# A change to a kernel

A Trainium2 kernel in Tile for eight cores. Each change is traced through the code before it is run; then its result is given, and at the end why.

## The inputs

From the reference program:

~~~python
D_MODEL = 1024
BATCH = 1
SEQ = 2048
DEPTH = 1
CONV_WIDTH = D_MODEL // 2
CONV_K = 3
RWKV_WIDTH = D_MODEL - CONV_WIDTH
HEAD_SIZE = 64
RWKV_HEADS = RWKV_WIDTH // HEAD_SIZE
D_DECAY_LORA = 64
D_AAA_LORA = 64
D_GATE_LORA = 128
D_FF = -(-8 * D_MODEL // (3 * 256)) * 256
N_MOD = 6
DEEPNORM_ALPHA = (2.0 * DEPTH) ** 0.25
DEEPNORM_BETA = (8.0 * DEPTH) ** -0.25
LN_EPS = 1e-5
GN_EPS = 64e-5
N_CONV_COLS = 3 * CONV_WIDTH
N_SHIFT_COLS = 3 * RWKV_WIDTH + D_DECAY_LORA + D_AAA_LORA + D_GATE_LORA
N_IN_COLS = N_CONV_COLS + N_SHIFT_COLS
kernel_name = "hymba_conv_rwkv7_deepnorm_adaln"
_drawn_inputs = setup_float32
def setup_float32(seed: int = 0) -> dict:
    key = jax.random.key(0)
    ks = jax.random.split(key, 24)
    def nrm(k, shape, scale):
        return jax.random.normal(k, shape, jnp.float32) * scale
    L, D = DEPTH, D_MODEL
    return {
        "x": nrm(ks[0], (BATCH, SEQ, D), 1.0),
        "c": nrm(ks[1], (BATCH, D), 1.0),
        "w_mod": nrm(ks[2], (L, D, N_MOD * D), 0.1 * D ** -0.5),
        "b_mod": nrm(ks[3], (L, N_MOD * D), 0.02),
        "w_in": nrm(ks[4], (L, D, N_IN_COLS), D ** -0.5),
        "conv_w": nrm(ks[5], (L, CONV_K, CONV_WIDTH), CONV_K ** -0.5),
        "mu_shift": jax.random.uniform(ks[6], (L, N_SHIFT_COLS), jnp.float32),
        "w0": jax.random.uniform(ks[7], (L, RWKV_WIDTH), jnp.float32, -5.0, -1.0),
        "w_decay_up": nrm(ks[8], (L, D_DECAY_LORA, RWKV_WIDTH), 0.1 * D_DECAY_LORA ** -0.5),
        "a0": nrm(ks[9], (L, RWKV_WIDTH), 0.1),
        "a_up": nrm(ks[10], (L, D_AAA_LORA, RWKV_WIDTH), 0.1 * D_AAA_LORA ** -0.5),
        "g_up": nrm(ks[11], (L, D_GATE_LORA, RWKV_WIDTH), D_GATE_LORA ** -0.5),
        "k_k": 0.85 + nrm(ks[12], (L, RWKV_WIDTH), 0.02),
        "k_a": 1.0 + nrm(ks[13], (L, RWKV_WIDTH), 0.02),
        "r_k": nrm(ks[14], (L, RWKV_HEADS, HEAD_SIZE), 0.1),
        "lnx_g": 1.0 + nrm(ks[15], (L, RWKV_WIDTH), 0.02),
        "lnx_b": nrm(ks[16], (L, RWKV_WIDTH), 0.02),
        "w_out": nrm(ks[17], (L, D, D), DEEPNORM_BETA * D ** -0.5),
        "ln1_g": 1.0 + nrm(ks[18], (L, D), 0.02),
        "ln1_b": nrm(ks[19], (L, D), 0.02),
        "w_ffn_in": nrm(ks[20], (L, D, 2 * D_FF), D ** -0.5),
        "w_ffn_out": nrm(ks[21], (L, D_FF, D), DEEPNORM_BETA * D_FF ** -0.5),
        "ln2_g": 1.0 + nrm(ks[22], (L, D), 0.02),
        "ln2_b": nrm(ks[23], (L, D), 0.02),
    }
def setup_float32(seed=0):
    import zlib
    import numpy as np
    out = dict(_drawn_inputs(seed))
    spreads = {}
    factors = {'w_decay_up': 8.0,
     'a0': 7.069,
     'a_up': 7.212,
     'k_k': 32.986,
     'k_a': 8.0,
     'lnx_g': 23.344,
     'lnx_b': 24.348,
     'ln1_g': 2.793,
     'ln1_b': 2.72,
     'ln2_g': 7.95,
     'ln2_b': 8.219}
    for name, (base, spread) in spreads.items():
        noise = np.random.default_rng([zlib.crc32(name.encode()), seed]).standard_normal(out[name].shape)
        drawn = base * np.exp(spread * noise) if base else spread * noise
        out[name] = __import__('jax').numpy.asarray(drawn.astype(out[name].dtype))
    for name, factor in factors.items():
        out[name] = (out[name] * factor).astype(out[name].dtype)
    return out
def setup_inputs():
    return {k: jnp.asarray(v).astype(jnp.bfloat16) for k, v in setup_float32(0).items()}
~~~

## The kernel

This version passes the check below. Parts that the changes do not touch are left out, as marked.

~~~python
import numpy as np
import ml_dtypes
import concourse.bass as bass
import concourse.tile as tile
from concourse import mybir
from concourse.kernels.custom_comms.mesh import tile_mesh_allgather_device
F = mybir.ActivationFunctionType
A = mybir.AluOpType
BF = mybir.dt.bfloat16
F32 = mybir.dt.float32
U8 = mybir.dt.uint8
X = mybir.AxisListType.X
RG = [list(range(8))]
NB = 2
P = 128
ALPHA = 2.0 ** 0.25
LN_EPS = 1e-5
GN_EPS = 64e-5
CDEC = float(np.exp(-0.5))
# ... lines 20 to 29 stand in the diff
    c = {}
    c["ident"] = np.eye(P, dtype=bf)
    lt = (p[:, None] < p[None, :]).astype(np.float32)
    le = (p[:, None] <= p[None, :]).astype(np.float32)
    c["mask4"] = np.concatenate([-lt, le, -lt, le], 1).astype(bf)
# ... lines 35 to 55 left out
class _K:
    def __init__(self, tc, ins, outs):
        self.tc, self.nc, self.ins, self.out = tc, tc.nc, ins, outs[0]
        self.last = {}
    def mm(self, key, ps, lhsT, rhs, start, stop, skip=False):
        nc, tc = self.nc, self.tc
        i = nc.tensor.matmul(ps, lhsT=lhsT, rhs=rhs, start=start, stop=stop, skip_group_check=skip)
        self._chain(key, i)
        return i
    def tr(self, key, ps, in_):
        n = in_.shape[0]
        i = self.nc.tensor.transpose(ps, in_, self.ident[0:n, 0:n])
        self._chain(key, i)
        return i
# ... lines 70 to 77 left out
    def ps(self, tag="a", dt=F32):
        pool = {"a": self.psA, "f": self.psF, "t": self.psT}[tag]
        return pool.tile([P, 512 if dt == F32 else 1024], dt, name="ps_" + tag, tag=tag)
    def slot(self, shape):
        return self.s1.tile(shape, BF, name="slot", tag="slot", bufs=self.NS)
    def load_ffn(self):
        nc, ins = self.nc, self.ins
        wfi = ins["w_ffn_in"][0, :, :].rearrange("(k p) f -> p k f", p=P)
        wfo = ins["w_ffn_out"][0, :, :].rearrange("(k p) f -> p k f", p=P)
        wg, wo = [], []
        for g in range(6):
            n4 = 4 if g < 5 else 2
# ... lines 90 to 100 left out
    def setup(self):
        nc, ins, s1 = self.nc, self.ins, self.s1
        self.cst = {}
        for k, v in _consts().items():
# ... lines 105 to 107 left out
            t = s1.tile(list(v.shape), d, name="c_" + k)
            self.cst[k] = t
        cs = _consts()
        def ld(k):
# ... lines 112 to 118 stand in the diff
        def prow(name, ap, nr, w=P):
            nonlocal n
# ... lines 121 to 134 stand in the diff
        prow("cw", ins["conv_w"][0, :, :].rearrange("k (t p) -> (k t) p", p=P), 12)
# ... lines 136 to 156 stand in the diff
        for name, pieces in (("k", (("k", 2048, 512), ("r", 1536, 512))), ("l", (("l", 3072, 256), ("v", 2560, 512))),
                             ("c", (("cb", 0, 512), ("cc", 512, 512))), ("u", (("cu", 1024, 512),))):
            t = self.slot([P, 8, sum(q[2] for q in pieces)])
            off = 0
            for nm, c0, w in pieces:
                nc.sync.dma_start(out=t[:, :, off:off + w], in_=wi[:, :, c0:c0 + w])
# ... lines 163 to 168 stand in the diff
                self.wup = s1.tile([65, 512], BF, name="wup")
                self.aup = s1.tile([65, 512], BF, name="aup")
                self.gup = s1.tile([P, 512], BF, name="gup")
                nc.sync.dma_start(out=self.wup[0:64, :], in_=ins["w_decay_up"][0, :, :])
                nc.sync.dma_start(out=self.wup[64:65, :], in_=ins["w0"][:, :])
                nc.sync.dma_start(out=self.aup[0:64, :], in_=ins["a_up"][0, :, :])
                nc.sync.dma_start(out=self.aup[64:65, :], in_=ins["a0"][:, :])
                nc.sync.dma_start(out=self.gup[:], in_=ins["g_up"][0, :, :])
                self.mx = s1.tile([P, 7, 64], U8, name="mx")
# ... lines 178 to 184 stand in the diff
            nc.sync.dma_start(out=t[:], in_=ins[k][0, :].partition_broadcast(P))
            self.bc[k] = t
# ... lines 187 to 219 stand in the diff
        self.nc.gpsimd.tensor_tensor(out=out, in0=in_, in1=self.mhalf[:, 0:n], op=A.pow)
    def affine_evac(self, out, in_, scale, bias, i):
        if i % 2 == 0:
            self.nc.scalar.activation(out=out, in_=in_, func=F.Identity, scale=scale, bias=bias)
        else:
            self.nc.vector.tensor_scalar(out=out, in0=in_, scalar1=scale, scalar2=bias, op0=A.mult, op1=A.add)
    def halo(self):
        nc = self.nc
        hT = self.s1.tile([P, 8, 2, 17], BF, name="haloT")
        nc.vector.memset(hT[:, :, :, 0:1], 0.0)
        pt = self.ps("t", BF)
        for k in range(8):
            self.tr(pt, pt[:, k * 32:k * 32 + 32], self.xh[:, k * P:(k + 1) * P])
        for k in range(8):
            self.affine_evac(hT[:, k, :, 1:17], pt[:, k * 32:k * 32 + 32].rearrange("p (r g) -> p r g", r=2),
# ... lines 235 to 243 stand in the diff
                nc.gpsimd.tensor_tensor(out=dg[:], in0=self.ident[:].unsqueeze(1).to_broadcast([P, 4, P]),
# ... lines 245 to 265 stand in the diff
        pt = self.ps("t", BF)
        for k in range(8):
            self.tr(pt, pt[:, k * P:(k + 1) * P], self.x[b][:, k * P:(k + 1) * P])
        for k in range(8):
            self.affine_evac(hT[:, k, 2:130], pt[:, k * P:(k + 1) * P], self.sc1[:, k:k + 1], self.sh1[:, k:k + 1], k)
    def proj(self, key, ps_ap, w, c0, n, hT, t0, nt):
        for k in range(8):
            self.mm(key, ps_ap, w[:, k, c0:c0 + n], hT[:, k, t0:t0 + nt], k == 0, k == 7)
    def mixed(self, b, name, j, out, ps, n=P):
# ... lines 275 to 280 left out
    def stage_proj(self, b):
        nc, s2 = self.nc, self.s2
        S = self.st[b]
        hT = S["hT"]
        def group(items):
            ps = self.ps("a")
            for i, (name, w, c0, n, j, out) in enumerate(items):
                self.proj(ps, ps[0:n, i * 129:(i + 1) * 129], self.win[w], c0, n, hT, 1, 129)
            for i, (name, w, c0, n, j, out) in enumerate(items):
                self.mixed(b, name, j, out, ps[:, i * 129:(i + 1) * 129], n)
        for nm in "rkv":
            S[nm] = s2.tile([P, 4, P], BF, name=nm + "T")
        S["wl"] = s2.tile([64, P], BF, name="wl")
        S["al"] = s2.tile([65, P], BF, name="al")
        S["gl"] = s2.tile([P, P], BF, name="gl")
        it = lambda nm, j: (nm, nm, j * P, P, j, S[nm][:, j, :])
        lw = [("w", "l", 0, 64, 0, S["wl"][:]), ("a", "l", 64, 64, 0, S["al"][0:64, :]), ("g", "l", 128, P, 0, S["gl"][:])]
        group([it("k", 0), it("k", 1)])
        group([it("k", 2), it("k", 3)])
        group(lw)
        group([it("r", 0), it("r", 1)])
        group([it("r", 2), it("r", 3)])
        group([it("v", 0), it("v", 1)])
        group([it("v", 2), it("v", 3)])
    def stage_prep(self, b):
        nc, s2, cst = self.nc, self.s2, self.cst
        S = self.st[b]
        V = nc.vector
        fl = lambda t: t[:].rearrange("p a b -> p (a b)")
        bc = lambda ap, w=P: ap.unsqueeze(2).to_broadcast([P, 4, w])
# ... lines 311 to 316 left out
        for j in range(4):
            self.mm(zp, zp[:, j * P:(j + 1) * P], self.wup[:, j * P:(j + 1) * P], wt[:], True, True)
        ap_ = self.ps("a")
        for j in range(4):
            self.mm(ap_, ap_[:, j * P:(j + 1) * P], self.aup[:, j * P:(j + 1) * P], S["al"][:], True, True)
        lw = s2.tile([P, 4, 129], F32, name="lw", tag="fa")
# ... lines 323 to 329 stand in the diff
        nc.gpsimd.memset(lw[:, :, 0:1], 0.0)
        V.tensor_scalar(out=lw[:, :, 1:129], in0=lw[:, :, 1:129], scalar1=-CDEC / 2, scalar2=-CDEC / 2, op0=A.mult, op1=A.add)
        L = s2.tile([P, 4, 129], F32, name="L", tag="fb")
        V.tensor_tensor_scan(out=fl(L), data0=cst["m01"][:], data1=fl(lw), initial=0.0, op0=A.mult, op1=A.add)
        V.tensor_tensor(out=lw[:], in0=L[:], in1=L[:, :, MID:MID + 1].to_broadcast([P, 4, 129]), op=A.subtract)
        Ep = s2.tile([P, 4, 129], BF, name="Ep")
# ... lines 336 to 344 stand in the diff
        S["eM"], S["eC"] = eM, eC
        V.tensor_scalar(out=asg[:], in0=asg[:], scalar1=0.5, scalar2=0.5, op0=A.mult, op1=A.add)
        kkr = s2.tile([P, 4, P], BF, name="kkr")
        V.tensor_tensor(out=kkr[:], in0=k[:], in1=bc(self.col("kk", 0, 4)), op=A.mult)
        sq = s2.tile([P, 4, P], BF, name="sq")
        nc.scalar.activation(out=fl(sq), in_=fl(kkr), func=F.Square)
# ... lines 351 to 354 left out
        V.tensor_scalar_max(out=s8[:], in0=ss[:, 0:8], scalar1=1e-24)
# ... lines 356 to 358 left out
        V.tensor_copy(out=rb[:].rearrange("p (h c) -> p h c", h=8), in_=r8[:].unsqueeze(2).to_broadcast([P, 8, 64]))
        rp = self.ps("a")
        for j in range(4):
            self.mm(rp, rp[:, j * P:(j + 1) * P], rb[:, j * P:(j + 1) * P], self.ident[:], True, True)
        kkn = s2.tile([P, 4, P], BF, name="kkn")
        V.tensor_tensor(out=fl(kkn), in0=rp[:], in1=fl(kkr), op=A.mult)
        k2 = s2.tile([P, 4, P], BF, name="k2")
        for j in range(4):
# ... lines 367 to 373 stand in the diff
        V.tensor_tensor(out=AR[:, :, 1, :], in0=r[:], in1=Ep[:, :, 1:129], op=A.mult)
        V.tensor_tensor(out=BT[:], in0=kkn[:], in1=asg[:], op=A.mult)
        V.tensor_tensor(out=BT[:], in0=BT[:], in1=En[:, :, 1:129], op=A.mult)
        V.tensor_tensor(out=KT[:], in0=k2[:], in1=En[:, :, 1:129], op=A.mult)
        Be = s2.tile([P, 4, P], BF, name="Be")
# ... lines 379 to 385 stand in the diff
        for j in range(4):
# ... lines 387 to 438 stand in the diff
                self.mm(zp, zp[:, h * 64:(h + 1) * 64], Ut[:, h, :], half(Zt[:, h, :], 1), True, True)
            if l < 6:
                xp = self.ps("a")
                for h in range(8):
                    self.mm(xp, xp[:, h * 64:(h + 1) * 64], Zt[:, h, :], half(Ut[:, h, :], 0), True, True)
                nc.vector.copy_predicated(out=half4(Xt, 0), mask=mask(self.mx), data=comp4(xp[:]))
            nc.vector.copy_predicated(out=half4(Zt, 1), mask=mask(self.mz), data=comp4(zp[:]))
        S["Z"] = Zt
# ... lines 447 to 458 stand in the diff
                self.mm(wp, wp[:, h * P:(h + 1) * P], Z[:, g * 4 + h, :], AM[:, g * 4 + h, :], True, True)
            dst = WU[:, g * 4:g * 4 + 4, :].rearrange("p h c -> p (h c)")
            if g == 0:
                nc.scalar.copy(out=dst, in_=wp[:])
            else:
                nc.vector.tensor_copy(out=dst, in_=wp[:])
        S["WU"] = WU
        gp = self.ps("a")
        for h in range(8):
            j, o = h // 2, 64 * (h % 2)
            be, ke = bk[:, h * 64:(h + 1) * 64], bk[:, 512 + h * 64:512 + (h + 1) * 64]
# ... lines 470 to 476 stand in the diff
        t = s2.tile([P, 4, 64], F32, name="ght")
        dg = s2.tile([P, 4, 64], F32, name="ghd")
        nc.gpsimd.tensor_tensor(out=dg[:], in0=self.cst["ip"][:].unsqueeze(1).to_broadcast([P, 4, 64]), in1=bc(S["eC"][:]), op=A.mult)
        nc.vector.tensor_tensor(out=t[:], in0=g3[:, :, 0:64], in1=bc(S["eM"][:]), op=A.mult)
        nc.vector.tensor_tensor(out=gh[:, :, 0:64], in0=t[:], in1=dg[:], op=A.add)
# ... lines 482 to 492 stand in the diff
        nc, s2 = self.nc, self.s2
        S = self.st[b]
        g4 = S["ghA"][:].rearrange("p r (j c) -> p r j c", j=4)
        SA = self.SA
        if b == 0:
            nc.vector.memset(SA[:, 0, :, :], 0.0)
        else:
            nc.vector.tensor_copy(out=SA[:, 0, :, :], in_=SA[:, 8, :, :])
        for r in range(8):
            if b == NB - 1 and r == 7:
                continue
            if b == 0 and r == 0:
                nc.vector.tensor_copy(out=SA[:, 1, :, :], in_=g4[:, 0, :, 64:128])
                continue
            ps = self.ps("a")
            for h in range(8):
                j, o = h // 2, 64 * (h % 2)
# ... lines 510 to 516 stand in the diff
                                    in1=S["eM"][o:o + 64, :].unsqueeze(1).unsqueeze(3).to_broadcast([64, 1, 4, 64]), op=A.mult)
        S["S0"] = S0
    def stage_conv(self, b):
# ... lines 520 to 527 stand in the diff
            self.proj(ps, ps[:, 0:130], self.win["cc"], c0, P, hT, 0, 130)
            self.proj(ps, ps[:, 130:260], self.win["cu"], c0, P, hT, 0, 130)
            self.proj(ps, ps[:, 260:388], self.win["cb"], c0, P, hT, 2, 128)
            cc = s2.tile([P, 130], BF, name="cc")
            nc.scalar.copy(out=cc[:], in_=ps[:, 0:130])
            z = s2.tile([P, 130], BF, name="z")
            nc.vector.tensor_tensor(out=z[:], in0=ps[:, 130:260], in1=cc[:], op=A.mult)
            t = s2.tile([P, P], F32, name="zt")
            nc.scalar.activation(out=t[:], in_=z[:, 0:128], func=F.Copy, scale=self.col("cw", j))
            nc.vector.scalar_tensor_tensor(out=t[:], in0=z[:, 1:129], scalar=self.col("cw", 4 + j), in1=t[:], op0=A.mult, op1=A.add)
            nc.vector.scalar_tensor_tensor(out=t[:], in0=z[:, 2:130], scalar=self.col("cw", 8 + j), in1=t[:], op0=A.mult, op1=A.add)
            nc.vector.tensor_tensor(out=yT[:, j, :], in0=ps[:, 260:388], in1=t[:], op=A.mult)
    def stage_post(self, b):
# ... lines 541 to 555 stand in the diff
        gp = self.ps("f")
        self.mm(gp, gp[:], S["sg"][:], self.gup[:], True, True)
        h3 = lambda ap: ap.rearrange("p (h c) -> p h c", h=8)
        bc = lambda ap: ap.unsqueeze(2).to_broadcast([P, 8, 64])
        bon = s2.tile([P, 8], F32, name="bon")
        V.tensor_copy(out=bon[:], in_=bp[:, 0:8])
        bv = s2.tile([P, 512], BF, name="bv")
        nc.gpsimd.tensor_tensor(out=h3(bv[:]), in0=h3(vt[:]), in1=bc(bon[:]), op=A.mult)
        nc.gpsimd.tensor_tensor(out=bv[:], in0=bv[:], in1=self.bc["lnx_b"][:], op=A.add)
# ... lines 565 to 573 stand in the diff
        V.tensor_scalar(out=var[:], in0=var[:], scalar1=1.0 / 64, scalar2=GN_EPS, op0=A.mult, op1=A.add)
        self.rsqrt(var[:], var[:], 8)
        yn = s2.tile([P, 512], BF, name="yn")
        V.tensor_tensor(out=h3(yn[:]), in0=h3(yc[:]), in1=bc(var[:]), op=A.mult)
        V.tensor_tensor(out=yn[:], in0=yn[:], in1=self.bc["lnx_g"][:], op=A.mult)
        V.tensor_tensor(out=yn[:], in0=yn[:], in1=bv[:], op=A.add)
        V.tensor_tensor(out=yn[:], in0=gp[:], in1=yn[:], op=A.mult)
        pt = self.ps("t", BF)
# ... lines 582 to 584 left out
    def ln(self, u, out, tag):
        V, s2 = self.nc.vector, self.s2
        st = s2.tile([P, 2, 6], F32, name="bnst")
        for i in range(2):
            V.bn_stats(out=st[:, i, :], in_=u[:, i * 512:(i + 1) * 512])
        mv = s2.tile([P, 2], F32, name="bnmv")
        V.bn_aggr(out=mv[:], in_=st[:].rearrange("p a b -> p (a b)"))
        rs = s2.tile([P, 1], F32, name="lnrs")
        V.tensor_scalar_add(out=rs[:], in0=mv[:, 1:2], scalar1=LN_EPS)
        self.rsqrt(rs[:], rs[:], 1)
        V.tensor_scalar(out=out[:], in0=u[:], scalar1=mv[:, 0:1], scalar2=rs[:, 0:1], op0=A.subtract, op1=A.mult)
    def stage_wout(self, b):
        nc, s2 = self.nc, self.s2
        V = nc.vector
        S = self.st[b]
        u = s2.tile([P, 1024], F32, name="u", bufs=1)
        for hh in range(2):
            ps = self.ps("f")
            for k in range(8):
                self.mm(ps, ps[:], S["yT"][:, k, :], self.wout[:, k, hh * 512:(hh + 1) * 512], k == 0, k == 7)
            V.tensor_tensor(out=u[:, hh * 512:(hh + 1) * 512], in0=ps[:], in1=self.gtb[0][:, hh * 512:(hh + 1) * 512], op=A.mult)
        V.scalar_tensor_tensor(out=u[:], in0=self.x[b][:], scalar=ALPHA, in1=u[:], op0=A.mult, op1=A.add)
        xn = s2.tile([P, 1024], BF, name="xn", bufs=1)
        self.ln(u, xn, "1")
# ... lines 609 to 660 stand in the diff
                tc.psum_pool(name="psA", bufs=4) as self.psA, tc.psum_pool(name="psF", bufs=3) as self.psF, \
                tc.psum_pool(name="psT", bufs=1) as self.psT:
            self.setup()
            self.pidv = nc.vector.partition_id()
            s1 = self.s1
# ... lines 666 to 672 stand in the diff
            self.omka = s1.tile([P, 4], F32, name="omka")
            nc.vector.tensor_scalar(out=self.omka[:], in0=self.col("ka", 0, 4), scalar1=-1.0, scalar2=1.0, op0=A.mult, op1=A.add)
            self.rkE = s1.tile([P, 4, 8], BF, name="rkE")
            nc.vector.tensor_tensor(out=self.rkE[:], in0=self.cst["sel"][:].rearrange("p (j h) -> p j h", j=4),
# ... lines 677 to 696 stand in the diff
~~~

## The check

Each version is built for the chip and then run in the instruction-level simulator with its race detector on. The run must end, and the outputs must be finite and agree with the reference within bounds. A version can fail by a data race, a semaphore race, a deadlock, NaN or inf, wrong values, a read of memory that it has not written, or a refusal by the build. The simulator fills memory that was never written with NaN and refuses most reads of bytes that still belong to an earlier tile. Tile gives a tile its slot at its first write; tiles of one tag take their slots in the order in which the code first writes them, while other ready work may be reordered; a deadlock over slots is found when the kernel is built. The race detector takes semaphore waits and drains, with what follows from them, as order. Queue order serves between TensorE's matmuls and transposes, except in the row-tile case below; on another engine it does not order a compute instruction's write after an earlier compute instruction's read, whatever the distance. It also counts as data races, when nothing orders them, two engines on one PSUM bank and 32-partition quadrant, reads included; two matmuls from different row tiles of one tiling mode into one bank and quadrant; and two Pool instructions in which different Q7 cores both read or both write the same 16 partitions, the cores being counted from each operand's start partition. A wait on an engine's compute instruction covers its earlier compute instructions. Most reads of SBUF or PSUM bytes last written under another tensor's name are refused, padding included.

## Change 1, to the kernel above

~~~diff
--- before.py
+++ after.py
@@ -20,10 +20,7 @@
 NFF = 22
 MID = 64
 def input_shard_spec():
-    return {
-        "w_mod": (None, None, ("core_a", "core_b", "hbm")),
-        "b_mod": (None, ("core_a", "core_b", "hbm")),
-    }
+    return {}
 def _consts():
     bf = ml_dtypes.bfloat16
     p = np.arange(P)
@@ -112,7 +109,20 @@
             nc.scalar.dma_start(out=self.cst[k][:], in_=nc.inline_tensor(cs[k], name="tbl" + k)[:, :])
         ld("ident")
         self.ident = self.cst["ident"]
-        pr = s1.tile([80, P], BF, name="prow")
+        pid = nc.sync.partition_id()
+        x = ins["x"]
+        wmr = ins["w_mod"][0, :, :].rearrange("(k p) f -> p k f", p=P)
+        wm1 = self.s2.tile([P, 8, 256], BF, name="wm1", tag="u")
+        wm2 = self.s2.tile([P, 8, 512], BF, name="wm2", tag="ghA")
+        pcr = s1.tile([14, P], BF, name="pcr")
+        r128 = lambda ap: ap.rearrange("o (t p) -> (o t) p", p=P)
+        nc.scalar.dma_start(out=pcr[0:8, :], in_=r128(ins["c"][:, :]))
+        nc.sync.dma_start(out=pcr[8:10, :], in_=r128(ins["b_mod"][:, bass.ds(pid * 256, 256)]))
+        nc.sync.dma_start(out=wm1[:], in_=wmr[:, :, bass.ds(pid * 256, 256)])
+        self.x = [s1.tile([P, 1024], BF, name=f"x{b}") for b in range(NB)]
+        nc.sync.dma_start(out=self.x[0][:], in_=x[0, bass.ds(pid * P, P), :])
+        nc.sync.dma_start(out=pcr[10:14, :], in_=r128(ins["b_mod"][:, bass.ds(pid * 512 + 2048, 512)]))
+        pr = s1.tile([66, P], BF, name="prow")
         nc.vector.memset(pr[:], 0.0)
         rows = {}
         n = 0
@@ -121,14 +131,15 @@
             nc.scalar.dma_start(out=pr[n:n + nr, 0:w], in_=ap)
             rows[name] = n
             n += nr
-        r128 = lambda ap: ap.rearrange("o (t p) -> (o t) p", p=P)
-        prow("c", r128(ins["c"][:, :]), 8)
-        prow("bm", r128(ins["b_mod"][:, :]), 6)
         mu = ins["mu_shift"]
         prow("mu", r128(mu[:, 0:1536]), 12)
         prow("muw", mu[:, 1536:1600], 1, 64)
         prow("mua", mu[:, 1600:1664], 1, 64)
         prow("mug", mu[:, 1664:1792], 1)
+        xh = self.s2.tile([32, 1024], BF, name="xh", tag="xn")
+        xr = x[0, :, :].rearrange("(g r) d -> r g d", r=P)
+        nc.scalar.dma_start(out=xh[0:16, :], in_=xr[126, :, :])
+        nc.scalar.dma_start(out=xh[16:32, :], in_=xr[127, :, :])
         prow("kk", r128(ins["k_k"][:, :]), 4)
         prow("ka", r128(ins["k_a"][:, :]), 4)
         prow("rk", ins["r_k"][0, :, :].rearrange("(j t) n -> j (t n)", t=2), 4)
@@ -136,21 +147,6 @@
         prow("l1g", r128(ins["ln1_g"][:, :]), 8)
         prow("l1b", r128(ins["ln1_b"][:, :]), 8)
         self.rows = rows
-        pid = nc.sync.partition_id()
-        self.x = []
-        x = ins["x"]
-        for b in range(NB):
-            t = s1.tile([P, 1024], BF, name=f"x{b}")
-            self.x.append(t)
-        nc.sync.dma_start(out=self.x[0][:], in_=x[0, bass.ds(pid * P, P), :])
-        wm = self.slot([P, 8, 768])
-        wmr = ins["w_mod"][0, :, :].rearrange("(k p) f -> p k f", p=P)
-        nc.sync.dma_start(out=wm[:, 0:4, :], in_=wmr[:, 0:4, :])
-        nc.sync.dma_start(out=wm[:, 4:8, :], in_=wmr[:, 4:8, :])
-        xh = self.s2.tile([32, 1024], BF, name="xh", tag="xo")
-        xr = x[0, :, :].rearrange("(g r) d -> r g d", r=P)
-        nc.scalar.dma_start(out=xh[0:16, :], in_=xr[126, :, :])
-        nc.scalar.dma_start(out=xh[16:32, :], in_=xr[127, :, :])
         self.xh = xh
         wi = ins["w_in"][0, :, :].rearrange("(k p) f -> p k f", p=P)
         self.win = {}
@@ -163,6 +159,7 @@
                 self.win[nm] = t[:, :, off:off + w]
                 off += w
             if name == "k":
+                nc.sync.dma_start(out=self.x[1][:], in_=x[0, bass.ds(pid * P + 1024, P), :])
                 for k in ("m01", "mask4", "sel", "ip"):
                     ld(k)
             if name == "l":
@@ -178,7 +175,7 @@
                 self.mz = s1.tile([P, 7, 64], U8, name="mz")
                 nc.sync.dma_start(out=self.mx[:], in_=nc.inline_tensor(cs["mx"], name="tblmx")[:, :].rearrange("p (l f) -> p l f", l=7))
                 nc.sync.dma_start(out=self.mz[:], in_=nc.inline_tensor(cs["mz"], name="tblmz")[:, :].rearrange("p (l f) -> p l f", l=7))
-        nc.sync.dma_start(out=self.x[1][:], in_=x[0, bass.ds(pid * P + 1024, P), :])
+        nc.sync.dma_start(out=wm2[:], in_=wmr[:, :, bass.ds(pid * 512 + 2048, 512)])
         self.bc = {}
         for k, w in (("lnx_g", 512), ("lnx_b", 512), ("ln1_g", 1024), ("ln1_b", 1024), ("ln2_g", 1024), ("ln2_b", 1024)):
             t = s1.tile([P, w], BF, name="bc_" + k)
@@ -187,33 +184,39 @@
         self.wout = self.slot([P, 8, 1024])
         nc.sync.dma_start(out=self.wout[:], in_=ins["w_out"][0, :, :].rearrange("(k p) f -> p k f", p=P))
         pt = self.ps("t", BF)
-        self.tr(pt, pt[:, 0:80], pr[:, :])
-        pc = s1.tile([P, 80], F32, name="pcol")
-        nc.vector.tensor_copy(out=pc[:], in_=pt[:, 0:80])
+        self.tr(pt, pt[:, 0:14], pcr[:, :])
+        pm = s1.tile([P, 14], F32, name="pmod")
+        nc.vector.tensor_copy(out=pm[:], in_=pt[:, 0:14])
+        th = s1.tile([P, 8], F32, name="cth")
+        nc.scalar.activation(out=th[:], in_=pm[:, 0:8], func=F.Tanh, scale=0.5)
+        sg = s1.tile([P, 8], F32, name="csg")
+        nc.vector.tensor_scalar(out=sg[:], in0=th[:], scalar1=0.5, scalar2=0.5, op0=A.mult, op1=A.add)
+        sc = s1.tile([P, 8], BF, name="csilu")
+        nc.vector.tensor_tensor(out=sc[:], in0=sg[:], in1=pm[:, 0:8], op=A.mult)
+        def modgather(w, nq, b0, nm):
+            mp = self.ps("a")
+            for q in range(nq):
+                for k in range(8):
+                    self.mm(mp, mp[:, q:q + 1], w[:, k, q * P:(q + 1) * P], sc[:, k:k + 1], k == 0, k == 7)
+            mloc = s1.tile([P, nq], F32, name="mloc" + nm)
+            nc.vector.tensor_tensor(out=mloc[:], in0=mp[:, 0:nq], in1=pm[:, b0:b0 + nq], op=A.add)
+            mall = s1.tile([P, 8, nq], F32, name="mall" + nm)
+            tile_mesh_allgather_device(self.tc, mall[:], mloc[:], "R p f -> S p R f", replica_groups=RG)
+            return mall[:].rearrange("p r f -> p (r f)")
+        m1 = modgather(wm1, 2, 8, "1")
+        self.sh1 = m1[:, 0:8]
+        sc1 = s1.tile([P, 8], F32, name="sc1")
+        nc.vector.tensor_scalar_add(out=sc1[:], in0=m1[:, 8:16], scalar1=1.0)
+        self.sc1 = sc1
+        self.modgather2 = lambda: modgather(wm2, 4, 10, "2")
+        pt = self.ps("t", BF)
+        self.tr(pt, pt[:, 0:66], pr[:, :])
+        pc = s1.tile([P, 66], F32, name="pcol")
+        nc.vector.tensor_copy(out=pc[:], in_=pt[:, 0:66])
         self.col = lambda k, j=0, n=1: pc[:, rows[k] + j:rows[k] + j + n]
         ommu = s1.tile([P, 15], F32, name="ommu")
         nc.vector.tensor_scalar(out=ommu[:], in0=self.col("mu", 0, 15), scalar1=-1.0, scalar2=1.0, op0=A.mult, op1=A.add)
         self.ommu = ommu
-        th = s1.tile([P, 8], F32, name="cth")
-        nc.scalar.activation(out=th[:], in_=self.col("c", 0, 8), func=F.Tanh, scale=0.5)
-        sg = s1.tile([P, 8], F32, name="csg")
-        nc.vector.tensor_scalar(out=sg[:], in0=th[:], scalar1=0.5, scalar2=0.5, op0=A.mult, op1=A.add)
-        sc = s1.tile([P, 8], BF, name="csilu")
-        nc.vector.tensor_tensor(out=sc[:], in0=sg[:], in1=self.col("c", 0, 8), op=A.mult)
-        mp = self.ps("a")
-        for q in range(6):
-            for k in range(8):
-                self.mm(mp, mp[:, q:q + 1], wm[:, k, q * P:(q + 1) * P], sc[:, k:k + 1], k == 0, k == 7)
-        mloc = s1.tile([P, 6], F32, name="mloc")
-        nc.vector.tensor_tensor(out=mloc[:], in0=mp[:, 0:6], in1=self.col("bm", 0, 6), op=A.add)
-        mall = s1.tile([P, 8, 6], F32, name="mall")
-        tile_mesh_allgather_device(self.tc, mall[:], mloc[:], "R p f -> S p R f", replica_groups=RG)
-        mf = mall[:].rearrange("p r f -> p (r f)")
-        self.mf = mf
-        self.sh1 = mf[:, 0:8]
-        sc1 = s1.tile([P, 8], F32, name="sc1")
-        nc.vector.tensor_scalar_add(out=sc1[:], in0=mf[:, 8:16], scalar1=1.0)
-        self.sc1 = sc1
         self.ones = s1.tile([P, P], BF, name="ones")
         nc.vector.memset(self.ones[:], 1.0)
     def rsqrt(self, out, in_, n):
@@ -235,9 +238,10 @@
                              self.sc1[:, k:k + 1], self.sh1[:, k:k + 1], k)
         self.haloT = hT
     def late_setup(self):
-        nc, s1, mf = self.nc, self.s1, self.mf
+        nc, s1 = self.nc, self.s1
+        mf = self.modgather2()
         self.gtb = []
-        for gi, q0 in enumerate((16, 40)):
+        for gi, q0 in enumerate((0, 24)):
             t = s1.tile([P, 1024], BF, name=f"gtb{gi}")
             for h in range(2):
                 dg = self.s2.tile([P, 4, P], BF, name="dg")
@@ -245,21 +249,20 @@
                                         in1=mf[:, q0 + 4 * h:q0 + 4 * h + 4].unsqueeze(2).to_broadcast([P, 4, P]), op=A.mult)
                 ps = self.ps("a")
                 self.mm(ps, ps[:], self.ones[:], dg[:].rearrange("p a b -> p (a b)"), True, True)
-                s = 1.0 if gi == 0 else 0.5
-                nc.scalar.activation(out=t[:, h * 512:(h + 1) * 512], in_=ps[:], func=F.Identity, scale=s, bias=self.cb[s][:])
+                nc.scalar.activation(out=t[:, h * 512:(h + 1) * 512], in_=ps[:], func=F.Identity, bias=self.cb[1.0][:])
             self.gtb.append(t)
         a2 = s1.tile([P, 8], F32, name="a2")
         b2 = s1.tile([P, 8], F32, name="b2")
         t2 = s1.tile([P, 8], F32, name="t2")
-        nc.vector.tensor_scalar_add(out=t2[:], in0=mf[:, 32:40], scalar1=1.0)
+        nc.vector.tensor_scalar_add(out=t2[:], in0=mf[:, 16:24], scalar1=1.0)
         nc.vector.tensor_tensor(out=a2[:], in0=t2[:], in1=self.col("l1g", 0, 8), op=A.mult)
         nc.vector.tensor_tensor(out=b2[:], in0=t2[:], in1=self.col("l1b", 0, 8), op=A.mult)
-        nc.vector.tensor_tensor(out=b2[:], in0=b2[:], in1=mf[:, 24:32], op=A.add)
+        nc.vector.tensor_tensor(out=b2[:], in0=b2[:], in1=mf[:, 8:16], op=A.add)
         self.a2, self.b2 = a2, b2
     def stage_x(self, b):
         nc = self.nc
         S = self.st[b]
-        hT = self.s2.tile([P, 8, 130], BF, name="hT")
+        hT = self.s2.tile([P, 8, 130], BF, name="hT", bufs=2)
         S["hT"] = hT
         pid = self.pidv
         nc.vector.tensor_copy(out=hT[:, :, 0:2].unsqueeze(3), in_=self.haloT[:, :, :, bass.ds(pid + 8 * b, 1)])
@@ -323,7 +326,7 @@
         nc.scalar.activation(out=lw[:, :, 1:129], in_=zp[:].rearrange("p (a b) -> p a b", a=4), func=F.Tanh, scale=0.5)
         asg = s2.tile([P, 4, P], BF, name="asg")
         nc.scalar.activation(out=fl(asg), in_=ap_[:], func=F.Tanh, scale=0.5)
-        sg = s2.tile([P, P], BF, name="sg")
+        sg = s2.tile([P, P], BF, name="sg", bufs=2)
         nc.scalar.activation(out=sg[:], in_=S["gl"][:], func=F.Tanh, scale=0.5)
         V.tensor_scalar(out=sg[:], in0=sg[:], scalar1=0.5, scalar2=0.5, op0=A.mult, op1=A.add)
         S["sg"] = sg
@@ -336,9 +339,9 @@
         En = s2.tile([P, 4, 129], BF, name="En")
         nc.scalar.activation(out=Ep[:], in_=lw[:], func=F.Exp)
         nc.scalar.activation(out=En[:], in_=lw[:], func=F.Exp, scale=-1.0)
-        eM = s2.tile([P, 4], F32, name="eM")
+        eM = s2.tile([P, 4], F32, name="eM", bufs=2)
         eE = s2.tile([P, 4], F32, name="eE")
-        eC = s2.tile([P, 4], F32, name="eC")
+        eC = s2.tile([P, 4], F32, name="eC", bufs=2)
         nc.scalar.activation(out=eM[:].unsqueeze(2), in_=L[:, :, MID:MID + 1], func=F.Exp)
         nc.scalar.activation(out=eE[:].unsqueeze(2), in_=lw[:, :, 128:129], func=F.Exp)
         nc.scalar.activation(out=eC[:].unsqueeze(2), in_=L[:, :, 128:129], func=F.Exp)
@@ -367,7 +370,7 @@
             V.tensor_scalar(out=k2[:, j, :], in0=asg[:, j, :], scalar1=self.col("ka", j), scalar2=self.omka[:, j:j + 1],
                             op0=A.mult, op1=A.add)
         V.tensor_tensor(out=k2[:], in0=k2[:], in1=k[:], op=A.mult)
-        AR = s2.tile([P, 4, 2, P], BF, name="AR")
+        AR = s2.tile([P, 4, 2, P], BF, name="AR", bufs=2)
         BT = s2.tile([P, 4, P], BF, name="BT")
         KT = s2.tile([P, 4, P], BF, name="KT")
         V.tensor_tensor(out=AR[:, :, 0, :], in0=kkn[:], in1=Ep[:, :, 0:128], op=A.mult)
@@ -379,7 +382,7 @@
         Ke = s2.tile([P, 4, P], BF, name="Ke")
         nc.gpsimd.tensor_tensor(out=Be[:], in0=BT[:], in1=bc(eE[:]), op=A.mult)
         nc.gpsimd.tensor_tensor(out=Ke[:], in0=KT[:], in1=bc(eE[:]), op=A.mult)
-        rk = s2.tile([P, 4, P], BF, name="rkT")
+        rk = s2.tile([P, 4, P], BF, name="rkT", bufs=2)
         nc.gpsimd.tensor_tensor(out=rk[:], in0=r[:], in1=k2[:], op=A.mult)
         S.update(AR=AR, BT=BT, KT=KT, rk=rk)
         pa = self.ps("t", BF)
@@ -387,52 +390,55 @@
             self.tr(pa, pa[:, j * P:(j + 1) * P], S["v"][:, j, :])
         for j in range(4):
             self.tr(pa, pa[:, 512 + j * P:512 + (j + 1) * P], AR[:, j, 0, :])
-        vt = s2.tile([P, 512], BF, name="vt")
+        vt = s2.tile([P, 512], BF, name="vt", bufs=2)
         nc.scalar.copy(out=vt[:], in_=pa[:, 0:512])
-        AM = s2.tile([P, 8, P], BF, name="AM")
+        AM = s2.tile([P, 8, P], BF, name="AM", bufs=2)
         nc.scalar.activation(out=AM[:, :, 0:64], in_=pa[:, 512:1024].rearrange("p (h c) -> p h c", h=8), func=F.Copy, scale=-1.0)
         pb = self.ps("t", BF)
         for j in range(4):
             self.tr(pb, pb[:, j * P:(j + 1) * P], Be[:, j, :])
         for j in range(4):
             self.tr(pb, pb[:, 512 + j * P:512 + (j + 1) * P], Ke[:, j, :])
-        bk = s2.tile([P, 1024], BF, name="bk")
+        bk = s2.tile([P, 1024], BF, name="bk", bufs=2)
         nc.scalar.copy(out=bk[:], in_=pb[:])
         S.update(vt=vt, AM=AM, bk=bk)
     def stage_scores(self, b):
         nc, s2 = self.nc, self.s2
         S = self.st[b]
-        scm = s2.tile([P, 8, 512], BF, name="scm")
+        scA = s2.tile([P, 8, 2, P], BF, name="scA")
+        scR = s2.tile([P, 8, 2, P], BF, name="scR", bufs=2)
+        m4 = self.cst["mask4"][:].rearrange("p (b a t) -> p b a t", a=2, b=2)
         for h in range(8):
             j, o = h // 2, 64 * (h % 2)
             ps = self.ps("a")
             ar = S["AR"][o:o + 64, j, :, :].rearrange("p a b -> p (a b)")
             self.mm(ps, ps[:, 0:256], S["BT"][o:o + 64, j, :], ar, True, True)
             self.mm(ps, ps[:, 256:512], S["KT"][o:o + 64, j, :], ar, True, True)
-            nc.vector.tensor_tensor(out=scm[:, h, :], in0=ps[:], in1=self.cst["mask4"][:], op=A.mult)
-        S["scm"] = scm
+            p4 = ps[:].rearrange("p (b a t) -> p b a t", a=2, b=2)
+            nc.vector.tensor_tensor(out=scA[:, h, :, :], in0=p4[:, :, 0, :], in1=m4[:, :, 0, :], op=A.mult)
+            nc.vector.tensor_tensor(out=scR[:, h, :, :], in0=p4[:, :, 1, :], in1=m4[:, :, 1, :], op=A.mult)
+        S["scA"], S["scR"] = scA, scR
     def stage_inv(self, b):
         nc, s2 = self.nc, self.s2
         S = self.st[b]
-        scm = S["scm"]
-        Xt = s2.tile([P, 8, P], BF, name="Xt")
-        Zt = s2.tile([P, 8, P], BF, name="Zt")
-        Ut = s2.tile([P, 8, P], BF, name="Ut")
+        scA = S["scA"]
+        xzu = s2.tile([P, 3, 8, P], BF, name="xzu", tag="xzu")
+        Xt, Zt, Ut = xzu[:, 0, :, :], xzu[:, 1, :, :], xzu[:, 2, :, :]
         idb = self.ident[:].unsqueeze(1).to_broadcast([P, 8, P])
-        nc.gpsimd.tensor_copy(out=Xt[:], in_=idb)
-        nc.gpsimd.tensor_copy(out=Zt[:], in_=idb)
-        nc.gpsimd.memset(Ut[:], 0.0)
-        fl = lambda t: t[:].rearrange("p h c -> p (h c)")
+        nc.gpsimd.tensor_copy(out=Xt, in_=idb)
+        nc.gpsimd.tensor_copy(out=Zt, in_=idb)
+        nc.gpsimd.memset(Ut, 0.0)
+        fl = lambda t: t.rearrange("p h c -> p (h c)")
         for l in range(7):
             m = 1 << l
             half = lambda ap, w: ap.rearrange("p (b two m) -> p b two m", two=2, m=m)[:, :, w, :]
             comp = lambda ap: ap.rearrange("p (b m) -> p b m", m=m)
             up = self.ps("a")
             for h in range(8):
-                self.mm(up, up[:, h * 64:(h + 1) * 64], scm[:, h, 0:128], half(Xt[:, h, :], 0), True, True)
+                self.mm(up, up[:, h * 64:(h + 1) * 64], scA[:, h, 0, :], half(Xt[:, h, :], 0), True, True)
             nc.scalar.copy(out=half(fl(Ut), 0), in_=comp(up[:]))
             mask = lambda t: t[:, l, :].rearrange("p (b m) -> p b m", m=m).unsqueeze(1).to_broadcast([P, 8, 64 // m, m])
-            half4 = lambda t, w: t[:].rearrange("p h (b two m) -> p h b two m", two=2, m=m)[:, :, :, w, :]
+            half4 = lambda t, w: t.rearrange("p h (b two m) -> p h b two m", two=2, m=m)[:, :, :, w, :]
             comp4 = lambda ap: ap.rearrange("p (h b m) -> p h b m", h=8, m=m)
             zp = self.ps("a")
             for h in range(8):
@@ -447,12 +453,12 @@
     def stage_comp(self, b):
         nc, s2 = self.nc, self.s2
         S = self.st[b]
-        scm, vt, bk, AM, Z = S["scm"], S["vt"], S["bk"], S["AM"], S["Z"]
+        scA, scR, vt, bk, AM, Z = S["scA"], S["scR"], S["vt"], S["bk"], S["AM"], S["Z"]
         mp = self.ps("a")
         for h in range(8):
-            self.mm(mp, mp[:, h * 64:(h + 1) * 64], scm[:, h, 256:384], vt[:, h * 64:(h + 1) * 64], True, True)
+            self.mm(mp, mp[:, h * 64:(h + 1) * 64], scA[:, h, 1, :], vt[:, h * 64:(h + 1) * 64], True, True)
         nc.scalar.copy(out=AM[:, :, 64:128], in_=mp[:].rearrange("p (h c) -> p h c", h=8))
-        WU = s2.tile([P, 8, P], BF, name="WU")
+        WU = s2.tile([P, 8, P], BF, name="WU", bufs=2)
         for g in range(2):
             wp = self.ps("a")
             for h in range(4):
@@ -470,7 +476,7 @@
             self.mm(gp, gp[o:o + 64, j * P:j * P + 64], WU[:, h, 0:64], be, True, True)
             self.mm(gp, gp[o:o + 64, j * P + 64:j * P + 128], be, WU[:, h, 64:128], True, False)
             self.mm(gp, gp[o:o + 64, j * P + 64:j * P + 128], ke, vt[:, h * 64:(h + 1) * 64], False, True)
-        gh = s2.tile([P, 4, P], BF, name="gh")
+        gh = s2.tile([P, 4, P], BF, name="gh", bufs=2)
         g3 = gp[:].rearrange("p (j c) -> p j c", j=4)
         bc = lambda ap: ap.unsqueeze(2).to_broadcast([P, 4, 64])
         nc.scalar.copy(out=gh[:, :, 64:128], in_=g3[:, :, 64:128])
@@ -482,11 +488,11 @@
         qp = self.ps("a")
         for h in range(8):
             j, o = h // 2, 64 * (h % 2)
-            self.mm(qp, qp[o:o + 64, j * P:(j + 1) * P], WU[:, h, 0:64], scm[:, h, 128:256], True, True)
-        qT = s2.tile([P, 4, P], BF, name="qT")
+            self.mm(qp, qp[o:o + 64, j * P:(j + 1) * P], WU[:, h, 0:64], scR[:, h, 0, :], True, True)
+        qT = s2.tile([P, 4, P], BF, name="qT", bufs=2)
         nc.vector.tensor_tensor(out=qT[:], in0=qp[:].rearrange("p (j c) -> p j c", j=4), in1=S["AR"][:, :, 1, :], op=A.add)
         S["qT"] = qT
-        ghA = s2.tile([P, 8, 512], BF, name="ghA", bufs=1)
+        ghA = s2.tile([P, 8, 512], BF, name="ghA")
         tile_mesh_allgather_device(self.tc, ghA[:], gh[:].rearrange("p j c -> p (j c)"), "R p f -> S p R f", replica_groups=RG)
         S["ghA"] = ghA
     def stage_prefix(self, b):
@@ -510,7 +516,7 @@
                 self.mm(ps, ps[o:o + 64, j * 64:(j + 1) * 64], g4[o:o + 64, r, j, 0:64], SA[o:o + 64, r, j, :], True, True)
             nc.vector.tensor_tensor(out=SA[:, r + 1, :, :], in0=ps[:, 0:256].rearrange("p (j c) -> p j c", j=4),
                                     in1=g4[:, r, :, 64:128], op=A.add)
-        S0 = s2.tile([P, 4, P], BF, name="S0")
+        S0 = s2.tile([P, 4, P], BF, name="S0", bufs=2)
         nc.gpsimd.memset(S0[:], 0.0)
         for o in (0, 64):
             nc.vector.tensor_tensor(out=S0[o:o + 64, :, o:o + 64].unsqueeze(1), in0=SA[o:o + 64, bass.ds(self.pidv, 1), :, :],
@@ -520,8 +526,7 @@
         nc, s2 = self.nc, self.s2
         S = self.st[b]
         hT = S["hT"]
-        yT = s2.tile([P, 8, P], BF, name="yT")
-        S["yT"] = yT
+        yT = S["yT"]
         for j in range(4):
             ps = self.ps("f")
             c0 = j * P
@@ -541,15 +546,15 @@
         nc, s2 = self.nc, self.s2
         V = nc.vector
         S = self.st[b]
-        scm, vt, WU = S["scm"], S["vt"], S["WU"]
+        scR, vt, WU = S["scR"], S["vt"], S["WU"]
         yp = self.ps("a")
         for h in range(8):
             j = h // 2
             if h % 2 == 0:
                 self.mm(yp, yp[:, j * P:(j + 1) * P], S["qT"][:, j, :], S["S0"][:, j, :], True, True)
             d = yp[:, h * 64:(h + 1) * 64]
-            self.mm(yp, d, scm[:, h, 128:256], WU[:, h, 64:128], False, False, True)
-            self.mm(yp, d, scm[:, h, 384:512], vt[:, h * 64:(h + 1) * 64], False, True, True)
+            self.mm(yp, d, scR[:, h, 0, :], WU[:, h, 64:128], False, False, True)
+            self.mm(yp, d, scR[:, h, 1, :], vt[:, h * 64:(h + 1) * 64], False, True, True)
         bp = self.ps("a")
         for j in range(4):
             self.mm(bp, bp[:, 0:8], S["rk"][:, j, :], self.rkE[:, j, :], j == 0, j == 3)
@@ -565,9 +570,9 @@
         mu = s2.tile([P, 8], F32, name="gmu")
         V.tensor_reduce(out=mu[:], in_=h3(yp[:]), axis=X, op=A.add)
         V.tensor_scalar(out=mu[:], in0=mu[:], scalar1=1.0 / 64, scalar2=None, op0=A.mult)
-        yc = s2.tile([P, 512], F32, name="yc", tag="fc")
+        yc = s2.tile([P, 512], F32, name="yc", tag="fa")
         V.tensor_tensor(out=h3(yc[:]), in0=h3(yp[:]), in1=bc(mu[:]), op=A.subtract)
-        ysq = s2.tile([P, 512], F32, name="ysq", tag="fd")
+        ysq = s2.tile([P, 512], F32, name="ysq", tag="fb")
         nc.scalar.activation(out=ysq[:], in_=yc[:], func=F.Square)
         var = s2.tile([P, 8], F32, name="gvar")
         V.tensor_reduce(out=var[:], in_=h3(ysq[:]), axis=X, op=A.add)
@@ -609,52 +614,49 @@
         pt = self.ps("t", BF)
         for k in range(8):
             self.tr(pt, pt[:, k * P:(k + 1) * P], xn[:, k * P:(k + 1) * P])
-        h2 = s2.tile([P, 8, P], BF, name="h2")
+        h2 = self.h2
         for k in range(8):
-            self.affine_evac(h2[:, k, :], pt[:, k * P:(k + 1) * P], self.a2[:, k:k + 1], self.b2[:, k:k + 1], k)
-        S["h2"] = h2
+            self.affine_evac(h2[:, k, b * P:(b + 1) * P], pt[:, k * P:(k + 1) * P], self.a2[:, k:k + 1], self.b2[:, k:k + 1], k)
         x1 = self.x[b]
         nc.gpsimd.tensor_tensor(out=x1[:], in0=xn[:], in1=self.bc["ln1_g"][:], op=A.mult)
         nc.gpsimd.tensor_tensor(out=x1[:], in0=x1[:], in1=self.bc["ln1_b"][:], op=A.add)
         S["x1"] = x1
-    def stage_ffn(self, b):
+    def stage_ffn(self):
         nc, s2 = self.nc, self.s2
         V = nc.vector
-        S = self.st[b]
         wg, wo = self.load_ffn()
-        f = s2.tile([P, NFF, P], BF, name="f", bufs=1)
-        for g in range(6):
-            n4 = 4 if g < 5 else 2
-            gp, up = self.ps("f"), self.ps("f")
-            for hh, ps in enumerate((gp, up)):
-                for i in range(n4):
-                    for k in range(8):
-                        self.mm(ps, ps[:, i * P:(i + 1) * P], wg[g][:, k, hh, i * P:(i + 1) * P], S["h2"][:, k, :], k == 0, k == 7)
-            w = n4 * P
-            th = s2.tile([P, 512], BF, name="th")
-            nc.scalar.activation(out=th[:, 0:w], in_=gp[:, 0:w], func=F.Tanh, scale=0.5)
-            gl = s2.tile([P, 512], BF, name="glu")
-            V.scalar_tensor_tensor(out=gl[:, 0:w], in0=th[:, 0:w], scalar=1.0, in1=gp[:, 0:w], op0=A.add, op1=A.mult)
-            V.tensor_tensor(out=f[:, g * 4:g * 4 + n4, :].rearrange("p a b -> p (a b)"), in0=up[:, 0:w], in1=gl[:, 0:w], op=A.mult)
-        u = s2.tile([P, 1024], F32, name="u", bufs=1)
-        for hh in range(2):
+        f0 = s2.tile([P, 11, 256], BF, name="f0", tag="xzu")
+        f1 = s2.tile([P, 11, 256], BF, name="f1", tag="ghA")
+        fs = lambda i: f0[:, i, :] if i < 11 else f1[:, i - 11, :]
+        for i in range(NFF):
+            g, c = i // 4, (i % 4) * P
             ps = self.ps("f")
-            for k in range(NFF):
-                self.mm(ps, ps[:], f[:, k, :], wo[k // 8][:, k % 8, hh * 512:(hh + 1) * 512], k == 0, k == NFF - 1)
-            V.tensor_tensor(out=u[:, hh * 512:(hh + 1) * 512], in0=ps[:], in1=self.gtb[1][:, hh * 512:(hh + 1) * 512], op=A.mult)
-        V.scalar_tensor_tensor(out=u[:], in0=S["x1"][:], scalar=ALPHA, in1=u[:], op0=A.mult, op1=A.add)
-        xo = s2.tile([P, 1024], BF, name="xo", bufs=1)
-        self.ln(u, xo, "2")
-        V.tensor_tensor(out=xo[:], in0=xo[:], in1=self.bc["ln2_g"][:], op=A.mult)
-        V.tensor_tensor(out=xo[:], in0=xo[:], in1=self.bc["ln2_b"][:], op=A.add)
-        oa = self.slot([P, 8, 1024])
-        tile_mesh_allgather_device(self.tc, oa[:], xo[:], "R p f -> S p R f", replica_groups=RG)
-        dst = self.out[0, b * 1024:(b + 1) * 1024, :].rearrange("(r p) d -> p r d", p=P)
-        nc.sync.dma_start(out=dst[:, 0:4, :], in_=oa[:, 0:4, :])
-        nc.scalar.dma_start(out=dst[:, 4:8, :], in_=oa[:, 4:8, :])
+            for hh in range(2):
+                for k in range(8):
+                    self.mm(ps, ps[:, hh * 256:(hh + 1) * 256], wg[g][:, k, hh, c:c + P], self.h2[:, k, :], k == 0, k == 7)
+            sl = s2.tile([P, 256], BF, name="sl", bufs=2)
+            nc.scalar.activation(out=sl[:], in_=ps[:, 0:256], func=F.Silu)
+            V.tensor_tensor(out=fs(i), in0=ps[:, 256:512], in1=sl[:], op=A.mult)
+        for b in range(NB):
+            u = s2.tile([P, 1024], F32, name="u")
+            for hh in range(2):
+                ps = self.ps("a")
+                for k in range(NFF):
+                    self.mm(ps, ps[:], fs(k)[:, b * P:(b + 1) * P], wo[k // 8][:, k % 8, hh * 512:(hh + 1) * 512], k == 0, k == NFF - 1)
+                V.tensor_tensor(out=u[:, hh * 512:(hh + 1) * 512], in0=ps[:], in1=self.gtb[1][:, hh * 512:(hh + 1) * 512], op=A.mult)
+            V.scalar_tensor_tensor(out=u[:], in0=self.x[b][:], scalar=ALPHA, in1=u[:], op0=A.mult, op1=A.add)
+            xo = s2.tile([P, 1024], BF, name="xo", tag="xn")
+            self.ln(u, xo, "2")
+            V.tensor_tensor(out=xo[:], in0=xo[:], in1=self.bc["ln2_g"][:], op=A.mult)
+            V.tensor_tensor(out=xo[:], in0=xo[:], in1=self.bc["ln2_b"][:], op=A.add)
+            oa = self.slot([P, 8, 1024])
+            tile_mesh_allgather_device(self.tc, oa[:], xo[:], "R p f -> S p R f", replica_groups=RG)
+            dst = self.out[0, b * 1024:(b + 1) * 1024, :].rearrange("(r p) d -> p r d", p=P)
+            nc.sync.dma_start(out=dst[:, 0:4, :], in_=oa[:, 0:4, :])
+            nc.scalar.dma_start(out=dst[:, 4:8, :], in_=oa[:, 4:8, :])
     def go(self):
         nc, tc = self.nc, self.tc
-        self.NS = 5
+        self.NS = 4
         self.st = [dict() for _ in range(NB)]
         with tc.sbuf_pool(name="s1", bufs=1) as self.s1, \
                 tc.sbuf_pool(name="s2", bufs=1) as self.s2, \
@@ -666,7 +668,7 @@
             self.cb = {}
             self.mhalf = s1.tile([P, 8], F32, name="mhalf")
             nc.vector.memset(self.mhalf[:], -0.5)
-            for v in (1.0, 0.5):
+            for v in (1.0,):
                 t = s1.tile([P, 1], F32, name=f"cb{int(v * 10)}")
                 nc.vector.memset(t[:], v)
                 self.cb[v] = t
@@ -677,20 +679,30 @@
                                     in1=self.col("rk", 0, 4).unsqueeze(2).to_broadcast([P, 4, 8]), op=A.mult)
             self.SA = s1.tile([P, 9, 4, 64], BF, name="SA")
             self.halo()
+            self.h2 = s1.tile([P, 8, 256], BF, name="h2")
             for b in range(NB):
-                self.stage_x(b)
-                self.stage_proj(b)
-                self.stage_prep(b)
-                self.stage_scores(b)
-                self.stage_inv(b)
-                self.stage_comp(b)
-                if b == 0:
-                    self.late_setup()
-                self.stage_conv(b)
-                self.stage_prefix(b)
-                self.stage_post(b)
-                self.stage_wout(b)
-            for b in range(NB):
-                self.stage_ffn(b)
+                self.st[b]["yT"] = self.s2.tile([P, 8, P], BF, name="yT", bufs=2)
+            self.stage_x(0)
+            self.stage_proj(0)
+            self.stage_prep(0)
+            self.stage_scores(0)
+            self.stage_x(1)
+            self.stage_proj(1)
+            self.stage_inv(0)
+            self.stage_comp(0)
+            self.stage_prep(1)
+            self.stage_scores(1)
+            self.stage_inv(1)
+            self.stage_prefix(0)
+            self.stage_comp(1)
+            self.stage_post(0)
+            self.stage_prefix(1)
+            self.stage_post(1)
+            self.stage_conv(0)
+            self.late_setup()
+            self.stage_conv(1)
+            self.stage_wout(0)
+            self.stage_wout(1)
+            self.stage_ffn()
 def kernel(tc, ins, outs):
     _K(tc, ins, outs).go()
~~~

### Trace

1. Hunks in order.
- `input_shard_spec` returns `{}`: `w_mod` and `b_mod` arrive whole.
- Setup loads: `pcr` [14,128]; `wm1` [P,8,256] on s2 tag "u"; `wm2` [P,8,512] on s2 tag "ghA"; `prow` shrinks to 66 rows; `xh` moves to tag "xn". The `x1` DMA moves, and the `wm` slot tile goes away.
- Modulation splits into `modgather(wm1,2,8,"1")` in setup and a lambda `modgather2` over `wm2`, called in `late_setup`.
- `late_setup`: indices shift by 16 and the 0.5 scale goes.
- Many s2 tiles gain `bufs=2`; `scm` splits into `scA` (one buffer) and `scR` (two). Xt, Zt and Ut become one tile `xzu`.
- `ghA` loses its explicit `bufs=1`, but the pool has `bufs=1`. `yc` and `ysq` move to tags "fa" and "fb".
- FFN: both batches together, `f0` on tag "xzu", `f1` on tag "ghA", Silu, and `xo` on tag "xn". NS goes from 5 to 4.
- `go` interleaves the two batches and calls `late_setup` after `stage_conv(0)`.

2. Modulation indices. Core r holds columns 256r..256r+255, so `mall` flattens to q = 2r + local, covering columns 0..2047: 0..7 is shift 1 and 8..15 is scale 1. `wm2` starts at 2048 + 512r, so its flat index is the old index minus 16: gates at 0 and 24, shift 2 at 8, scale 2 at 16. All four uses match. `pcr` rows are 0–7 for c, 8–9 for the first bias and 10–13 for the second, and `b0` is 8 and 10. All 14 rows are written before the transpose. Closed.

3. Row table. The removed rows are 8 + 6 = 14, and 80 − 14 = 66. `ommu` reads 15 columns from "mu", which are mu 12 + muw + mua + mug = 15. Closed.

4. Space. The `bufs=2` additions per partition are hT 2080, sg 256, eM/eC 32, AR 2048, rkT 1024, vt 1024, AM 2048, bk 2048, WU 2048, gh 1024, qT 1024, S0 1024, yT 2048. scA + scR adds 4096 over `scm`, `sl` is 1024, and h2 grows by 2048: about 24.9 KB. Gone are one 16384-byte slot, `f` 5632, `xo` 2048, and `th` and `glu` 2048: about 26 KB, before counting "fc" and "fd". There is no meaningful net growth. Closed.

5. Slots with NS = 4. k, l, c and u take four. `wout` needs the k slot, last read in `stage_proj(1)`. No input to that stage needs `wout`, and its first reader is `stage_wout(0)`. The FFN weights then follow the releases of l (proj 1), c and u (conv 1) and `wout` (wout 1). The order inside `load_ffn` is left out. Nothing printed closes a cycle here.

6. Single-buffered tiles across the interleave. `kT`, `rT`, `vT` of batch 0 have their last readers in `stage_prep(0)`, before `stage_proj(1)` writes the next ones. `scA(0)` is read last in `stage_comp(0)`, before `stage_scores(1)`. `xzu(0)` ends with Z in `stage_comp(0)`, before `stage_inv(1)`. `hT(0)`, `AR(0)`, `scR(0)`, `vt(0)` and `WU(0)` live on to later stages and have two buffers. `yT` is first written after its tile() calls, one buffer for each batch. Closed.

7. Tags "u" and "xn". `wm1` is read last by the matmuls of `modgather(wm1, ...)` in setup, and the first `u` is written in `stage_wout(0)`. `xh` is last read in `halo()`, before `xn`. "fa" goes lw(0), lw(1), yc(0), yc(1), each read out before the next in code. Closed.

8. Tag "ghA", one slot. First writes in code order: `wm2` (setup DMA), ghA(0) (the allgather in `stage_comp(0)`), ghA(1) (`stage_comp(1)`), then `f1`. Question: is `wm2` released before ghA(0) needs the slot? Its only readers are in `self.mm(mp, mp[:, q:q + 1], w[:, k, q * P:(q + 1) * P], ...)` when `modgather2` runs. The lambda is only stored in setup; the call is `mf = self.modgather2()` in `late_setup`. In `go` that comes after `stage_comp(0)`, `stage_prefix(0)`, `stage_comp(1)`, both posts, `stage_prefix(1)` and `stage_conv(0)`. So ghA(0)'s first write must wait for 32 matmuls traced much later.

9. Could the scheduler hoist those 32 matmuls ahead? Their operands `wm2` and `sc` are ready early, so data does not forbid it. Their output is `mp = self.ps("a")`, a psA tile of tag "a" with four banks. Tiles of one tag are first written in code order, so `mp` cannot take a bank before all earlier "a" tiles are first written.

10. Which earlier "a" tiles need ghA? `stage_prefix(0)`: r = 0 is copied from `g4[:, 0, :, 64:128]` and skips PSUM. For r = 1 a `ps = self.ps("a")` is first written by a matmul with lhsT `g4[o:o + 64, r, j, 0:64]`, and `g4` is a view of `S["ghA"]`. r = 4 does the same, and r = 7 too, since the skip applies only to `b == NB - 1`. So seven "a" tiles ahead of `mp` cannot be written until ghA(0) holds gathered data.

11. The ring: ghA(0) waits for the release of `wm2`; the release waits for the matmuls into `mp`; `mp` waits its turn behind the "a" tile of `stage_prefix(0)`, r = 1; that tile's matmul reads ghA(0). The number of banks does not matter, since the order of first writes makes the edge. ghA(1) in `stage_comp(1)` queues in the same place.

12. Does an alternative order of "ghA" first writes help? `wm2` is written by `nc.sync.dma_start(out=wm2[:], ...)` in setup, ahead of ghA(0) in code, so ghA(0) cannot go first. Even if it could, `wm2` would then wait for the prefix reads, but the stated order does not allow that. The ring stands on every schedule.

13. Remaining places. The FFN drops the 0.5 because Silu replaces `(tanh+1)*x`, which is twice SiLU; the Trainium skill lists Silu among ScalarE's functions. PSUM widths: one "f" bank holds 2 × 256 = 512 floats. The "xzu" slot of 6144 bytes holds `f0`'s 5632. `wout` and FFN matmuls read `self.h2` per batch columns, written for both b. In the score split, `p4[b,a]` maps 0:128 to scA[0], 128:256 to scR[0], 256:384 to scA[1] and 384:512 to scR[1], as the consumers use them. No fault there.

14. Weighing. One fault stands: the single "ghA" slot held by `wm2` until `late_setup`, while the PSUM "a" tiles before it need that slot's next tenant. It is certain on every schedule and comes up while slots are assigned, at build, before any value could be wrong. The forecast is a deadlock over slots.

Verdict before the run: it deadlocks (chance of passing: 4 in 100).

### Result

The version deadlocked.

~~~text
concourse.bass_interp.DeadlockException: Deadlock detected!
Tile ghA_1074 (needed by I-1076, InstRemoteDMABroadcastHostgenTriggerAnt from custom_comms/mesh.py::135) is waiting for a slot of tag 'ghA' (without tag= or offset=, a tile's tag is its name) of pool 's2' (bufs=1); all of that tag's slots are held by wm2_118.
Tile slot_2212 (needed by I-2213, InstDMACopy from kernel.py::90) is waiting for a slot of tag 'slot' (without tag= or offset=, a tile's tag is its name) of pool 's1' (bufs=4); all of that tag's slots are held by slot_165, slot_168, slot_183, slot_2209.
Tile ps_f_2005 (needed by I-2006, InstMatmult from kernel.py::59) is waiting for a slot of tag 'f' of pool 'psF' (bufs=3); all of that tag's slots are held by ps_f_1605, ps_f_1735, ps_f_1971.
If the tiles on a line above must be live at the same time, raise bufs= for their tag or give some of them another tag.
Core 0, ins I-1079, InstRemoteDMABroadcastHostgenTriggerAnt from custom_comms/mesh.py::144 deadlocked waiting for instruction I-1076, InstRemoteDMABroadcastHostgenTriggerAnt from custom_comms/mesh.py::135 to complete in instruction I-1079
Core 0, ins I-1080, InstRemoteWaitInc from custom_comms/mesh.py::156 deadlocked waiting for instruction I-1079, InstRemoteDMABroadcastHostgenTriggerAnt from custom_comms/mesh.py::144 to complete in instruction I-1080
Core 0, ins I-1080, InstRemoteWaitInc from custom_comms/mesh.py::156 deadlocked waiting for instruction I-1076, InstRemoteDMABroadcastHostgenTriggerAnt from custom_comms/mesh.py::135 to start in instruction I-1080
Core 0, ins I-1431, InstTensorCopy from kernel.py::511 deadlocked waiting for instruction I-1080, InstRemoteWaitInc from custom_comms/mesh.py::156 to complete in instruction I-1431
Core 0, ins I-1433, InstMatmult from kernel.py::59 deadlocked waiting for instruction I-1080, InstRemoteWaitInc from custom_comms/mesh.py::156 to complete in instruction I-1433
[cut]
~~~

## Trying a fix

Steps 8 to 11 found this fault: ghA_1074, needed by I-1076 in `stage_comp(0)`, waits for the one slot that wm2_118 holds. A repair must trace the readers of `wm2` before `self.stage_comp(0)`; calling `modgather2` there keeps the shared tag and leaves the rest of `late_setup` late.

~~~diff
--- before.py
+++ after.py
@@ -240,5 +240,5 @@
     def late_setup(self):
         nc, s1 = self.nc, self.s1
-        mf = self.modgather2()
+        mf = self.mf2
         self.gtb = []
         for gi, q0 in enumerate((0, 24)):
@@ -690,4 +690,5 @@
             self.stage_proj(1)
             self.stage_inv(0)
+            self.mf2 = self.modgather2()
             self.stage_comp(0)
             self.stage_prep(1)
~~~

The 32 matmuls into `mp` now precede every "a" tile that needs `ghA`, so `wm2` is released before ghA(0). The gathered result lies in an s1 tile of its own, so no space is added. The number of gathers stays six, in one order on all cores. The waits for slot_2212 and ps_f_2005 look like followers. The left-out order in `load_ffn` with four slots, and values never yet compared, are the remaining risk. Chance of passing: 77 in 100.

The patched version passed the check.

The run confirms that tracing `modgather2` before `self.stage_comp(0)` removes the deadlock; the patched version was not run on a chip. The waits for slot_2212 and ps_f_2005 did not return, so no second fault was hidden. The patch cures the fault and keeps the shared tag. It gives up the late place of the second gather; the rest of `late_setup` stays late. A call between `self.setup()` and that line, as after `stage_prep(0)`, meets the same condition. The try's "must" is too strict. By the slot rule the matmuls may also be traced after `self.stage_comp(0)` and moved ahead, as long as no "a" tile before `mp` needs `ghA`; a call just before `self.stage_prefix(0)` leaves none. A tag of its own for `wm2`, or a second slot, would also open the ring where the space allows. Neither of these last two was run.

## Why change 1 failed

By the check's slot rule, tiles of one tag are first written in code order, and with one buffer the next tenant waits for every reader of the one before. The readers of `wm2` must therefore be free to run before ghA(0) is written. Before the change `ghA` had its tag to itself, and `wm` lay in a tile of tag "slot", read in setup.

On a chip. The build stops while the instructions are being ordered, so no program exists and nothing reaches a chip.

The trace in hindsight. The forecast was right, by the real cause. Steps 8 to 11 decided it: the single slot, the late call, and the tag order of psA that blocks a hoist.

Step 10's seven "a" tiles are those that read ghA(0) directly: r = 1 to 7 of batch 0, as r = 0 is copied and the skip needs `b == NB - 1`. As a list of the tiles ahead of `mp` that need gathered data it is incomplete: `stage_prefix(1)` adds seven, r = 0 to 6, that read ghA(1), and each `yp` of `stage_post` needs that data through `S["S0"]`. One such tile is enough for the ring.

Step 13 is false in "`wout` and FFN matmuls read `self.h2` per batch columns". The matmuls of `stage_wout` read `S["yT"]` and `self.wout`; that stage writes `self.h2[:, k, b * P:(b + 1) * P]`, and the first FFN matmuls read `self.h2[:, k, :]`, both batches at once. The slip does not touch the forecast.

Step 4 recounts: the `bufs=2` list sums to 17,728, and with 4096, 1024 and 2048 gives 24,896; the removals give 26,112. Step 5 rested on the left-out order inside `load_ffn`; the patched version, which does not change it, closes that doubt, as it closes the space sum and the indices.

To carry over. When a prefetched tile is put on the tag of a later tile with one buffer, list the prefetched tile's readers and check that all of them can run before the later tile's first write. A reader traced after that write is safe only if nothing it waits for, PSUM tag order included, waits for the later tile.
